# A change to a kernel

A Trainium2 kernel in raw Bass. Each change is traced through the code before it is run; then its result is given, and at the end why.

## The inputs

From the reference program:

~~~python
D_MODEL = 1024
BATCH = 1
SEQ = 1024
DEPTH = 1
DEC_BATCH = 8
DEC_SEQ = 8
PAST_LEN = 512
PAGE_SIZE = 128
DIFF_HEADS = 8
DIFF_HEAD_DIM = 64
DIFF_V_DIM = 2 * DIFF_HEAD_DIM
ROT_DIM = DIFF_HEAD_DIM // 4
ROPE_THETA = 500000.0
Q_BLOCK = 128
RET_HEADS = 4
RET_KEY_DIM = 256
RET_VALUE_DIM = 512
RET_THETA = 10000.0
RET_CHUNK = 128
FFN_HIDDEN = ((8 * D_MODEL // 3 + 255) // 256) * 256
NORM_EPS = 1e-5
NEG_INF = -1e30
DIFF_QK_W = DIFF_HEADS * 2 * DIFF_HEAD_DIM
DIFF_V_W = DIFF_HEADS * DIFF_V_DIM
RET_QK_W = RET_HEADS * RET_KEY_DIM
RET_V_W = RET_HEADS * RET_VALUE_DIM
IN_WIDTHS = (DIFF_QK_W, DIFF_QK_W, DIFF_V_W, RET_QK_W, RET_QK_W, RET_V_W, RET_V_W, D_MODEL, D_MODEL)
IN_W = sum(IN_WIDTHS)
kernel_name = "hybrid_diffattn_retention_decode_step"
F32 = jnp.float32
_drawn_inputs = setup_inputs
def setup_inputs(seed: int = 0) -> dict:
    key = jax.random.key(seed)
    ks = jax.random.split(key, 24)
    n_pages = PAST_LEN // PAGE_SIZE
    n_used = DEC_BATCH * n_pages
    n_phys = n_used + n_used // 4
    page_table = jax.random.permutation(ks[0], n_phys)[:n_used].reshape(DEC_BATCH, n_pages).astype(jnp.int32)
    def nrm(k, shape, scale):
        return scale * jax.random.normal(k, shape, F32)
    return {
        "x_prompt": nrm(ks[1], (BATCH, SEQ, D_MODEL), 1.0),
        "x_sample": nrm(ks[2], (DEC_BATCH, DEC_SEQ, D_MODEL), 1.0),
        "cache_k": nrm(ks[3], (DEPTH, n_phys, PAGE_SIZE, DIFF_HEADS, 2, DIFF_HEAD_DIM), 1.0),
        "cache_v": nrm(ks[4], (DEPTH, n_phys, PAGE_SIZE, DIFF_HEADS, DIFF_V_DIM), 1.0),
        "state_ret": nrm(ks[5], (DEPTH, DEC_BATCH, RET_HEADS, RET_KEY_DIM, RET_VALUE_DIM), 0.5),
        "page_table": page_table,
        "norm_mix_g": 1.0 + nrm(ks[6], (DEPTH, D_MODEL), 0.02),
        "w_in": nrm(ks[7], (DEPTH, D_MODEL, IN_W), D_MODEL ** -0.5),
        "b_gate": nrm(ks[8], (DEPTH, 2 * D_MODEL), 0.02),
        "lambda_q1": nrm(ks[9], (DEPTH, DIFF_HEAD_DIM), 0.1),
        "lambda_k1": nrm(ks[10], (DEPTH, DIFF_HEAD_DIM), 0.1),
        "lambda_q2": nrm(ks[11], (DEPTH, DIFF_HEAD_DIM), 0.1),
        "lambda_k2": nrm(ks[12], (DEPTH, DIFF_HEAD_DIM), 0.1),
        "subln_g": 1.0 + nrm(ks[13], (DEPTH, DIFF_V_DIM), 0.02),
        "w_pa": nrm(ks[14], (DEPTH, DIFF_V_W, D_MODEL), DIFF_V_W ** -0.5),
        "w_pb": nrm(ks[15], (DEPTH, RET_V_W, D_MODEL), RET_V_W ** -0.5),
        "w_o": nrm(ks[16], (DEPTH, D_MODEL, D_MODEL), D_MODEL ** -0.5),
        "norm_ffn_g": 1.0 + nrm(ks[17], (DEPTH, D_MODEL), 0.02),
        "w_gu": nrm(ks[18], (DEPTH, D_MODEL, 2 * FFN_HIDDEN), D_MODEL ** -0.5),
        "w_down": nrm(ks[19], (DEPTH, FFN_HIDDEN, D_MODEL), FFN_HIDDEN ** -0.5),
        "norm_final_g": 1.0 + nrm(ks[20], (D_MODEL,), 0.02),
    }
def setup_inputs(seed=0):
    import zlib
    import numpy as np
    out = dict(_drawn_inputs(seed))
    spreads = {}
    factors = {'b_gate': 8.0,
     'lambda_q1': 8.0,
     'lambda_k1': 8.0,
     'subln_g': 6.538,
     'norm_ffn_g': 4.284,
     'norm_final_g': 2.957}
    for name, (base, spread) in spreads.items():
        noise = np.random.default_rng([zlib.crc32(name.encode()), seed]).standard_normal(out[name].shape)
        drawn = base * np.exp(spread * noise) if base else spread * noise
        out[name] = __import__('jax').numpy.asarray(drawn.astype(out[name].dtype))
    for name, factor in factors.items():
        out[name] = (out[name] * factor).astype(out[name].dtype)
    return out
~~~

## The kernel

This version passes the check below. Parts that the changes do not touch are left out, as marked.

~~~python
import math
from contextlib import ExitStack
import numpy as np
import concourse.bass as bass
from concourse import mybir
F = mybir.dt.float32
R = mybir.dt.float32r
I32 = mybir.dt.int32
BF = mybir.dt.bfloat16
ALU = mybir.AluOpType
ACT = mybir.ActivationFunctionType
AX = mybir.AxisListType
D = 1024
TP = 1024
DB, DS = 8, 8
TS = DB * DS
# ... lines 17 to 100 left out
        self.i, self.per, self.at = i, per, self.n
# ... lines 102 to 112 left out
def hybrid_layer(nc, x_prompt, x_sample, cache_k, cache_v, state_ret, page_table, norm_mix_g, w_in, b_gate,
# ... lines 114 to 172 left out
    psum = ctx.enter_context(nc.psum_tensor("psum", [128, 8, 512], F))
# ... lines 174 to 344 left out
        p, (full, free, bank) = rows(t), norm_banks[tag]
# ... lines 346 to 1039 left out
    s_prob = acc1[:, 5632:5632 + PAST + DS]
# ... lines 1041 to 1048 left out
    v_own = gain[0:DS, 0:D]
# ... lines 1050 to 1076 left out
    class Beside:
# ... lines 1078 to 1080 left out
        def to(self, kg):
            while self.at is not None and self.at < kg:
                self.at = next(self.steps, None)
# ... lines 1084 to 1138 left out
    def sp_kr_decode(sp):
# ... lines 1140 to 1144 left out
        def load_own(s):
            sp.dma_start(v_own, proj[TP + DS * s:TP + DS * (s + 1), VA:VA + D]).then_inc(vo_loaded, 16)
# ... lines 1147 to 1157 left out
        beside = Beside(unit_steps())
        numbers = first_pages
        for s in range(DB):
# ... lines 1161 to 1168 left out
            for p in range(NPG):
                beside.to(at + 5 * p + 2)
# ... lines 1171 to 1174 left out
            beside.to(at + 29)
        beside.to(at + 30)
# ... lines 1177 to 1181 left out
        beside.to(math.inf)
        sp.wait_ge(s_out_t_full, DB)
        sp_load_v(sp, 1)
    def pe_kr_decode(pe):
# ... lines 1186 to 1210 left out
        def scores_new(s):
            for e in range(2):
                for j in range(4):
                    last = nc.tensor.matmul(psum[32 * j:32 * j + 32, SN, 0:DS], queries(4 * e + j),
                                            k_new_t[:, 4 * e + j, s * DS:(s + 1) * DS], start=e == 0, stop=e == 1)
            last.then_inc(s_full, 1)
        def weights(s):
            pe.wait_ge(s_comb_ready, s + 1)
            pe.wait_ge(s_mix_ready, s)
            for b in range(NPG + 1):
                m = 128 if b < NPG else DS
# ... lines 1222 to 1224 left out
        def outputs(s):
# ... lines 1226 to 1228 left out
            for p in range(NPG + 1):
                if p < NPG:
                    pe.wait_ge(pg_loaded[p], 16 * (2 * s + 2))
                for j in range(4):
# ... lines 1233 to 1236 left out
                    else:
                        last = nc.tensor.matmul(out, s_mix_t[0:DS, NPG, 16 * j:16 * j + 16], v_own[:, cols],
# ... lines 1239 to 1270 left out
    def act_kr_decode(act):
# ... lines 1272 to 1282 left out
        beside = Beside(unit_steps())
        for s in range(DB):
            at = dec_kg(s)
            for p in range(NPG):
                beside.to(at + 5 * p)
                page(s, p)
            beside.to(at + 22)
            act.wait_ge(s_max, s + 1)
            act.wait_ge(s_mix_full, s)
            nc.scalar.activation(s_prob, psum[:, ST:ST + 2, :].rearrange("p b n -> p (b n)")[:, 0:PAST + DS],
                                 ACT.Exp, bias=neg_max[0][:, 0:1], accum_out=sums[0][:, 0:1]).then_inc(s_exp, 1)
            beside.to(at + 25)
# ... lines 1295 to 1297 left out
            nc.scalar.copy(s_mix_t[0:DS, NPG, :], psum[0:DS, BM, NPG * TS:(NPG + 1) * TS]).then_inc(s_mix_ready, 1)
            beside.to(at + 29)
# ... lines 1300 to 1302 left out
        beside.to(math.inf)
    def dve_kr_decode(dve):
# ... lines 1305 to 1341 left out
        def widen(s):
            dve.wait_ge(s_full, s)
            for c in range(2):
                r = slice(c * DHD, (c + 1) * DHD)
                wide = q_wide[r, :].rearrange("p (e y) -> p e y", y=144)[:, :, 0:128].rearrange("p e (j x) -> p e j x", x=32)
                last = nc.vector.tensor_scalar(
                    wide[:, :, :, c * DS:(c + 1) * DS],
                    q_new_t[r, :, s * DS:(s + 1) * DS].rearrange("p (e j) t -> p e j t", j=4), DHD ** -0.5, None, ALU.mult)
            last.then_inc(wide_ready, 1)
        beside = Beside(unit_steps())
        widen(0)
        for s in range(DB):
            at = dec_kg(s)
            beside.to(at + 20)
            flat = psum[:, ST:ST + 2, :].rearrange("p b n -> p (b n)")
            dve.wait_ge(s_full, s + 1)
            dstep.done(nc.vector.tensor_tensor(flat[:, PAST:PAST + DS], flat[:, PAST:PAST + DS], comb[:, TS + 2:TS + 2 + DS],
                                               ALU.add))
            dstep.wait(dve)
            nc.vector.tensor_reduce(neg_max[0][:, 0:1], flat[:, 0:PAST + DS], AX.X, ALU.max, negate=True).then_inc(s_max, 1)
# ... lines 1362 to 1368 left out
            beside.to(at + 32)
            dve.wait_ge(s_out_t_full, s + 1)
            for e in range(2):
                last = nc.vector.tensor_scalar(
                    o_new.rearrange("p (j e) t -> p e j t", e=2)[:, e, :, s * DS:(s + 1) * DS],
                    psum[:, BQ, e * 136:e * 136 + 128].rearrange("p (j x) -> p j x", x=32)[:, :, 0:DS], 1.0, None,
# ... lines 1375 to 1380 left out
        beside.to(math.inf)
# ... lines 1382 to 1393 left out
    BT, BO, BU, BR, BG, BN, BA = 0, 1, 2, 3, 4, 6, 7
# ... lines 1395 to 1420 left out
    nqk_t = gain[:, 768:1024].rearrange("p (k n) -> p k n", n=TS)
# ... lines 1422 to 1466 left out
    nt_full = sem("nt_full")
    nt_read = sem("nt_read")
    nq_ready = sem("nq_ready")
# ... lines 1470 to 1474 left out
    nr_full = sem("nr_full")
# ... lines 1476 to 1481 left out
    def row_bank(c):
        return BN if c == CHB - 1 else BR
# ... lines 1484 to 1487 left out
    QUAD_BANKS = (BO, BR, BN, BA)
# ... lines 1489 to 1491 left out
        at = mark if g == 0 else chunk_kg(-(-(mark - 11 - LAG) // BEAT)) + 11
# ... lines 1493 to 1514 left out
    def sp_gates(sp):
# ... lines 1516 to 1547 left out
        def own_rows(g, j, width, col):
            row = TP + 32 * (g % 2) + DS * j
            return proj[row:row + DS, g // 2 * width + col:(g // 2 + 1) * width + col]
        def load_own_keys(g):
# ... lines 1552 to 1555 left out
            for j in range(4):
                sp.dma_start(own_k[32 * j:32 * j + DS, :], own_rows(g, j, RK, KR)).then_inc(own_k_loaded, 16)
        def load_own_values(g):
            sp.wait_ge(nu_full, 8 * g)
            for j in range(4):
                sp.dma_start(own_v[32 * j:32 * j + DS, :], own_rows(g, j, RV, VR)).then_inc(own_v_loaded, 16)
# ... lines 1562 to 1587 left out
                        load_own_values(g + 1)
                    if row % 8 == 5 and x == 9:
                        sp.wait_ge(n_stored, 16 * i)
                        wait_gates(i)
                        sp.dma_start(nr_gate, sample_rows(gates, i)).then_inc(ng_loaded, 16)
                    if row % 8 == 7 and x == 3 and i + 1 < RH:
                        sp_load_qk_inputs(sp, i + 1)
                        sp_load_inputs(sp, i + 1)
                    if row % 8 == 7 and x == 9 and i + 1 < RH:
                        sp_load_own_rows(sp, i + 1)
                    if row % 8 == 7 and x == 11:
                        sp.wait_ge(n_ready, i + 1)
                        sp.dma_start(sample_rows(r_t, i), nr_gate).then_inc(n_stored, 16)
                    if (row, x) == (ROWS - 2, 23):
                        sp.wait_ge(s_a_stored, 16)
                        for j in range(3):
                            sp.wait_ge(ns_stored[j], 16 * 2 * RH)
                        sp_refill(sp, 0, 0)
                        sp_refill(sp, 0, 1)
                    if (row, x) == (ROWS - 1, 9):
                        sp.wait_ge(ns_stored[3], 16 * 2 * RH)
                        sp_refill(sp, 0, 2)
                    if row == ROWS - 1 and x in LOAD_AT:
                        sp_refill(sp, 0, LOAD_AT[x])
            yield 24 * ROWS + 5
            sp.wait_ge(upd_full, 2 * CHB)
            sp.dma_start(edge[:, SG:SG + T], gates[G_A:G_A + 128, :]).then_inc(sg_loaded, 16)
            store_gate(ROWS - 1)
        for s in range(2):
            sp.sem_inc(gate_stored[s], 16)
        sp.wait_ge(a_ready, 2 * DH)
        for j in range(4):
            load_state(0, j)
        load_decay(0)
        load_decay(1)
        load_chunk(0)
        load_values(0)
        load_own_values(0)
        for s in range(2):
            sp.wait_ge(a_stored[s], 16 * DH)
        beside = Beside(gate_steps())
        beside.to(LAG + 2)
        load_chunk(1)
        for c in range(CHB):
            at = chunk_kg(c)
            beside.to(at + 6)
            if c:
                store_rows(c - 1)
            beside.to(at + 10)
            if c + 1 < CHB:
                load_values(c + 1)
            beside.to(at + 12)
            load_gate(c)
            beside.to(at + 14)
            if c % NC == NC - 1:
                sp.wait_ge(state_ready, 2 * c + 2)
                sp.dma_start(ret_prompt[0, 0, c // NC, :, :].rearrange("(k p) e -> p k e", p=128), state).then_inc(
                    state_stored, 16)
            beside.to(at + 16)
            if c + 2 < CHB:
                load_chunk(c + 2)
            if c % NC == 2 and 2 <= c // NC + 1 < RH:
                load_decay(c // NC + 1)
        beside.to(math.inf)
        store_rows(CHB - 1)
        sp.wait_ge(rg_stored, 16 * CHB)
        sp.wait_ge(state_stored, 16 * RH)
        sp.wait_ge(n_stored, 16 * RH)
        for s in range(2):
            sp.wait_ge(gate_stored[s], 16 * (1 + ROWS // 2))
    def pe_gates(pe):
        issued = {"inner": 0, "rows": 0, "quads": 0}
        def sample_piece(row, x):
            g, r = divmod(row, 4)
            i, m = divmod(row, 8)
            if (m, x) == (0, 12):
                pe.wait_ge(n_loaded, 80 * (i + 1) if i else 32)
                pe.wait_ge(n_ready, i)
                for src, a in ((nq_in, 0), (nk_in, KT)):
                    for b in range(KT):
# ... lines 1668 to 1675 stand in the diff
                last.then_inc(nqk_full, 1)
            if (r, x) == (1, 6):
# ... lines 1678 to 1684 stand in the diff
                for b in range(KT):
                    for j in range(4):
                        last = nc.tensor.matmul(psum[32 * j:32 * j + 16, BA, :], q_own[:, b, g % 2 * 4 + j, :],
                                                n_state[j][:, b, :], start=m == 5 and b == 0, stop=b == KT - 1)
                last.then_inc(nr_full, 1)
            if 24 * row + x in QUAD_AT:
                quad = QUAD_AT[24 * row + x]
                of, b = divmod(quad, 2)
                if b == 0:
                    pe.wait_ge(own_ready, of + 2)
                    pe.wait_ge(own_v_loaded, 64 * (of + 1))
                    pe.wait_ge(nr_read, 3 * (of // 2) + (3 if of % 2 else 1))
                pe.wait_ge(rnorm_ready, issued["inner"])
                pe.wait_ge(r_ready, issued["rows"])
                pe.wait_ge(ns_ready, 4 * quad)
                for q, bank in enumerate(QUAD_BANKS):
                    nc.tensor.matmul(psum[:, bank, :], own_k[32 * q:32 * q + DS, b * 128:(b + 1) * 128],
                                     own_v[32 * q:32 * q + DS, :], start=True, stop=True,
                                     tile_position=(32 * q, 0)).then_inc(nu_full, 1)
                issued["quads"] += 1
            if (m, x) == (7, 4):
                pe.wait_ge(nn_ready, i + 1)
                pe.wait_ge(ns_ready, 2 * DB * (i + 1))
                for v in range(VT):
                    last = nc.tensor.transpose(psum[:, BN, v * 128:(v + 1) * 128], nr_rows[:, v * 128:(v + 1) * 128],
                                               ident[:, :])
                last.then_inc(nrr_full, 1)
        def last_row():
            row = ROWS - 1
            w, m, s = W_FM + row // 4, row % 4, row // 4 % 2
            for k in range(KD):
                for c, (a, width) in enumerate(CHUNKS):
                    q = 3 * row + c
                    if k == 0 and c == 1:
                        pe.wait_ge(ns_ready, 2 * DB * RH)
                    elif k == 0:
                        pe.wait_ge(bank_free, RING + G_FM + gate_holder(q) + 1)
                    sample_piece(row, 3 * k + c)
                    for n, (wt, x) in enumerate(((w_h, xt_h1), (w_h, xt_l1), (w_l, xt_h1))):
                        last = nc.tensor.matmul(psum[:, gate_bank(q), 0:width], wt[s][:, k, m * 128:(m + 1) * 128],
                                                x[:, k, a:a + width], start=k == 0 and n == 0, stop=k == KD - 1 and n == 2)
                    if k == KD - 1:
                        last.then_inc(bank_full, 1)
                    elif c == 2:
                        last.then_inc(xt_free, 1)
                    yield
        def gate_groups():
            for q in range(3 * ROWS - 3):
                row, c = divmod(q, 3)
                w, m, s, (a, width) = W_FM + row // 4, row % 4, row // 4 % 2, CHUNKS[c]
                if q == 0:
                    pe.wait_ge(out_read, STEPS)
                elif q == 1:
                    pe.wait_ge(x_read, len(X_ORDER) - 1)
                else:
                    pe.wait_ge(bank_free, RING + G_FM + q - 1)
                for k in range(KD):
                    sample_piece(row, 8 * c + k)
                    if m == 0 and c == 0 and k % 4 == 0:
                        pe.wait_ge(w_split, split_count(w, k // 4))
                    for n, (wt, x) in enumerate(((w_h, xt_h1), (w_h, xt_l1), (w_l, xt_h1))):
                        last = nc.tensor.matmul(psum[:, BG + q % 2, 0:width], wt[s][:, k, m * 128:(m + 1) * 128],
                                                x[:, k, a:a + width], start=k == 0 and n == 0, stop=k == KD - 1 and n == 2)
                    if k == KD - 1:
                        last.then_inc(bank_full, 1)
                    yield
            yield from last_row()
        groups = gate_groups()
        def gate(n):
            for _ in range(n):
                next(groups)
        def transposes(c):
            pe.wait_ge(rc_loaded, 32 * (c + 1))
            pe.wait_ge(pt_ready, c)
            for x, a in ((rq_in, 0), (rk_in, KT)):
                for k in range(KT):
                    last = nc.tensor.transpose(psum[:, BT, (a + k) * 128:(a + k + 1) * 128], x[:, k * 128:(k + 1) * 128],
                                               ident[:, :])
            last.then_inc(rt_full, 1)
        def products(c):
# ... lines 1765 to 1826 left out
    def act_gates(act):
        def sample_piece(row, x):
            g, r = divmod(row, 4)
            i, m = divmod(row, 8)
            if (m, x) == (0, 14):
                act.wait_ge(nt_full, i + 1)
# ... lines 1833 to 1835 left out
                nc.scalar.copy(nqk_t, psum[:, BN, 0:2 * KT * TS].rearrange("p (k n) -> p k n", n=TS)).then_inc(nt_read, 1)
# ... lines 1837 to 1857 left out
                                     psum[:, gate_bank(q), 0:width], ACT.Sigmoid)
                nc.scalar.copy(edge[:, row % 2 * T + a:row % 2 * T + a + width],
                               psum[:, gate_bank(q), 0:width]).then_inc(sg_ready, 1)
                act.wait_ge(sg_ready, q + 1)
                act.sem_inc(bank_free, 1)
            else:
                if c == 0:
                    act.wait_ge(gate_stored[row % 2], 16 * (row // 2 + 1))
                    if row == 16:
                        act.wait_ge(gate_mul, 48)
                        act.wait_ge(const_loaded, 48)
                nc.scalar.activation(edge[:, row % 2 * T + a:row % 2 * T + a + width], psum[:, gate_bank(q), 0:width],
                                     ACT.Sigmoid, bias=bias[:, row - 16:row - 15]).then_inc(bank_free, 1)
                if c == 2:
                    act.wait_ge(bank_free, RING + G_FM + q + 1)
                    act.sem_inc(gate_ready, 1)
        def gate_steps():
            for row in range(ROWS):
                for x in range(24):
                    yield 24 * row + x
                    if x % 8 == 0 and (row or x) and (row < ROWS - 1 or x == 0):
                        unit(3 * row + x // 8 - 1)
                    sample_piece(row, x)
                    if row == ROWS - 1 and x in HIGH_AT:
                        act_refill(act, 0, HIGH_AT.index(x))
            yield 24 * ROWS
            for c in range(3):
                unit(3 * ROWS - 3 + c)
            act_refill(act, 0, KD - 1)
        beside = Beside(gate_steps())
        def chunk_t(c):
            act.wait_ge(rt_full, c + 1)
            act.wait_ge(ro_full, c)
            nc.scalar.copy(qk_t, psum[:, BT, :].rearrange("p (k n) -> p k n", n=128)).then_inc(rt_read, 1)
        def chunk_decay(c):
            i = c // NC
            act.wait_ge(rd_loaded[i % 2], 16 * (i // 2 + 1))
            act.wait_ge(rc_loaded, 32 * (c + 1))
            act.wait_ge(upd_full, 2 * c)
            nc.scalar.activation(k_dec_high, rk_in, ACT.Copy, scale=decay[i % 2][:, 129:130]).then_inc(kv_split, 1)
        def values_high(c):
            act.wait_ge(rv_loaded, 16 * (c + 1))
            act.wait_ge(kv_split, 4 * c + 2)
            nc.scalar.copy(rv_high, rv_in).then_inc(kv_split, 1)
        beside.to(LAG - 7)
        chunk_t(0)
        chunk_decay(0)
        beside.to(LAG - 3)
        values_high(0)
        for c in range(CHB):
            at = chunk_kg(c)
            beside.to(at + 4)
            act.wait_ge(ro_full, c + 1)
            act.wait_ge(rr_full, c)
            act.wait_ge(rvar_ready, c - 1 if c else 0)
            nc.scalar.activation(r_rows, psum[:, BO, :], ACT.Square, scale=decay[c // NC % 2][:, 128:129],
                                 accum_out=r_sq[c % 2]).then_inc(rsq_ready, 1)
            if c + 1 < CHB:
                beside.to(at + 9)
                chunk_decay(c + 1)
                beside.to(at + 11)
                chunk_t(c + 1)
                beside.to(at + 13)
                values_high(c + 1)
        beside.to(math.inf)
    def dve_root(dve, z, seed):
        v, y = root_v, root_y
        dstep.wait(dve)
        dstep.done(nc.vector.tensor_scalar(seed, v.bitcast(I32), 1, None, ALU.logical_shift_right))
        dstep.wait(dve)
        dstep.done(nc.vector.tensor_scalar(y.bitcast(I32), seed, -1.0, float(0x5f3759df), ALU.mult, ALU.add))
        dstep.wait(dve)
        for c in (-3.0, -12.0, -768.0):
            dstep.done(nc.vector.scalar_tensor_tensor(z, y, v, y, ALU.mult, ALU.mult))
            dstep.wait(dve)
            dstep.done(nc.vector.scalar_tensor_tensor(y, z, c, y, ALU.add, ALU.mult))
            dstep.wait(dve)
        dstep.done(nc.vector.tensor_scalar(y, y, -1.0 / 8192.0, None, ALU.mult))
        dstep.wait(dve)
    def dve_gates(dve):
        def sample_piece(row, x):
            g, r = divmod(row, 4)
            i, m = divmod(row, 8)
            if (m, x) == (0, 16):
                dve.wait_ge(nt_read, i + 1)
                dve.wait_ge(n_loaded, 80 * (i + 1))
                dve.wait_ge(nr_full, 2 * i)
                for b in range(KT):
# ... lines 1946 to 1957 stand in the diff
                    last = nc.vector.tensor_tensor(
                        np_t.rearrange("p (j r) -> p j r", r=32)[:, :, 8 * h:8 * h + 8],
                        psum[0:TS, BN, 32 * h:32 * h + 32].rearrange("p (j t) -> p j t", t=DS),
                        n_decay[:, 32 * h:32 * h + 32].rearrange("p (j t) -> p j t", t=DS), ALU.mult)
                last.then_inc(np_ready, 1)
            if 24 * row + x - 1 in QUAD_AT:
                quad = QUAD_AT[24 * row + x - 1]
                of, b = divmod(quad, 2)
                dve.wait_ge(rd_loaded[of // 2 % 2], 16 * (of // 4 + 1))
                dve.wait_ge(nr_full, of + 1)
                for q, bank in enumerate(QUAD_BANKS):
                    dve.wait_ge(nu_full, 4 * quad + q + 1)
                    s = n_state[q][:, b, :]
                    nc.vector.scalar_tensor_tensor(s, s, decay[of // 2 % 2][:, 131:132], psum[:, bank, :], ALU.mult,
                                                   ALU.add).then_inc(ns_ready, 1)
            if (m, x) == (5, 9):
# ... lines 1974 to 1980 stand in the diff
                nc.vector.tensor_scalar(nr_rows, nr_rows, root_y, None, ALU.mult).then_inc(nn_ready, 1)
                dve.wait_ge(nn_ready, i + 1)
            if (m, x) == (7, 6):
                dve.wait_ge(nrr_full, i + 1)
                dve.wait_ge(ng_loaded, 16 * (i + 1))
                turned = psum[:, BN, :].rearrange("p (v j r) -> p v j r", v=VT, r=32)
                for h in range(2):
                    rows_h = nr_gate[:, :, 32 * h:32 * h + 32].rearrange("p v (j t) -> p v j t", t=DS)
                    last = nc.vector.tensor_tensor(rows_h, turned[:, :, :, 8 * h:8 * h + 8], rows_h, ALU.mult)
                last.then_inc(n_ready, 1)
        def unit(q):
            row, c = divmod(q, 3)
            a, width = CHUNKS[c]
            raw = edge[:, row % 2 * T + a:row % 2 * T + a + width]
            dve.wait_ge(sg_ready, q + 1)
            nc.vector.tensor_tensor(raw, raw, edge[:, SG0 + 384 * (q % 2):SG0 + 384 * (q % 2) + width],
                                    ALU.mult).then_inc(gate_mul, 1)
            if c == 2:
                dve.wait_ge(gate_mul, q + 1)
                dve.sem_inc(gate_ready, 1)
        def gate_steps():
            for row in range(ROWS):
                for x in range(24):
                    yield 24 * row + x
                    if x % 8 == 0 and 0 < 3 * row + x // 8 <= 48:
                        unit(3 * row + x // 8 - 1)
                    sample_piece(row, x)
                    if row == ROWS - 1 and x in LOW_AT:
                        dve_refill(dve, 0, LOW_AT.index(x))
        dve.wait_ge(a_ready, 2 * DH)
        dve.wait_ge(bank_full, G_FM)
        for s in range(2):
            dve.wait_ge(a_stored[s], 16 * DH)
        dstep.done(nc.vector.memset(q_own, 0.0))
        nc.vector.memset(own_k, 0.0).then_inc(own_ready, 1)
        dstep.wait(dve)
        beside = Beside(gate_steps())
        def between(c):
            i = c // NC
            dve.wait_ge(rd_loaded[i % 2], 16 * (i // 2 + 1))
            dve.wait_ge(qk_full, c + 1)
            dve.wait_ge(ro_full, c)
            dstep.done(nc.vector.tensor_tensor(p_t, psum[:, BT, 0:128], decay[i % 2][:, 0:128], ALU.mult))
            dstep.done(nc.vector.tensor_tensor(p_high, psum[:, BT, 0:128], decay[i % 2][:, 0:128], ALU.mult))
            dstep.wait(dve)
            nc.vector.tensor_tensor(p_low, p_t, p_high.bitcast(F), ALU.subtract).then_inc(pt_ready, 1)
        def keys_low(c):
            i = c // NC
            dve.wait_ge(kv_split, 4 * c + 1)
            nc.vector.scalar_tensor_tensor(k_dec_low, rk_in, decay[i % 2][:, 129:130], k_dec_high.bitcast(F), ALU.mult,
                                           ALU.subtract).then_inc(kv_split, 1)
        def values_low(c):
            dve.wait_ge(kv_split, 4 * c + 3)
            nc.vector.tensor_tensor(rv_low, rv_in, rv_high.bitcast(F), ALU.subtract).then_inc(kv_split, 1)
        def new_state(c, k):
            i, n = divmod(c, NC)
            dve.wait_ge(upd_full, 2 * c + k + 1)
            dve.wait_ge(ro_full, c + 1)
            if n == 0:
                dve.wait_ge(state_stored, 16 * i)
                last = nc.vector.tensor_copy(state[:, k, :], psum[:, BU, :])
            else:
                last = nc.vector.scalar_tensor_tensor(state[:, k, :], state[:, k, :], decay[i % 2][:, 130:131],
                                                      psum[:, BU, :], ALU.mult, ALU.add)
            last.then_inc(state_ready, 1)
        def gated(c):
            dve.wait_ge(rr_full, c + 1)
            dve.wait_ge(rg_loaded, 16 * (c + 1))
            slot = r_gate.rearrange("p b n -> p (b n)")
            nc.vector.tensor_tensor(slot, psum[:, row_bank(c), :], slot, ALU.mult).then_inc(r_ready, 1)
        def normalise(c):
            dve.wait_ge(rsq_ready, c + 1)
            dstep.done(nc.vector.tensor_scalar(root_v, r_sq[c % 2], 1.0 / RV, EPS, ALU.mult, ALU.add))
            z, seed = psum[:, BR, 0:1], psum[:, BR, 1:2]
            dve_root(dve, z, seed.bitcast(I32))
            dve.sem_inc(rvar_ready, 1)
            nc.vector.tensor_scalar(r_rows, psum[:, BO, :], decay[c // NC % 2][:, 128:129], root_y, ALU.mult,
                                    ALU.mult).then_inc(rnorm_ready, 1)
        beside.to(LAG - 5)
        keys_low(0)
        beside.to(LAG - 3)
        between(0)
        beside.to(LAG - 2)
        values_low(0)
        for c in range(CHB):
            at = chunk_kg(c)
            beside.to(at + 4)
# ... lines 2068 to 2074 stand in the diff
            if c + 1 < CHB:
                beside.to(at + 11)
                keys_low(c + 1)
                beside.to(at + 14)
                values_low(c + 1)
                beside.to(at + 16)
                between(c + 1)
        beside.to(math.inf)
        gated(CHB - 1)
        dve_refill(dve, 0, KD - 1)
    def xin(n, width):
        if n < NT:
            return gain[:, 0:width] if n % 2 == 0 else edge[:, T:T + width]
        return edge[:, 0:width] if n % 2 else edge[:, T:T + width]
    h_keep = nc.dram_tensor("h_keep", [T, D], F).ap()
    READ_BY = {"A11": "c11", "S2": "u2", "A12": "c11", "S3": "u3", "S1": "u4", "A22": "c21", "S4": "c12"}
    def fast_no(n, name):
        return 7 * (n - FRONT) + OPERANDS[False].index(name)
    s1_sum, s2_sum = (gain[:, 512 * i:512 * (i + 1)].rearrange("p (k n) -> p k n", n=128) for i in range(2))
    part_a, part_b = edge[:, 0:HT], edge[:, HT:T]
    def part_c(n):
        return edge[:, T * (1 + n % 2):T * (1 + n % 2) + HT]
    def part_d(n):
        return edge[:, T * (1 + n % 2) + HT:T * (2 + n % 2)]
    def halves(x):
        return x.rearrange("p (c n) -> p c n", c=2)
    def both(n, name):
        bank = 2 * (fast_no(n, name) % 4)
        return psum[:, bank:bank + 2, 0:HC]
    def op_h(o):
        return w_h[0][:, o % SLOTS, :].rearrange("p (k n) -> p k n", n=128)
    def op_l(o):
        return w_l[0][:, o % SLOTS, :].rearrange("p (k n) -> p k n", n=128)
    def op_source(n, name):
        if name in ("S1", "S2"):
            return s1_sum if name == "S1" else s2_sum
        up, h = {"A11": (0, 0), "A12": (0, 1), "A21": (1, 0), "A22": (1, 1), "S3": (1, 0), "S4": (0, 1)}[name]
        return stage[h][:, :, 256 * up + 128 * (n % 2):256 * up + 128 * (n % 2) + 128]
    def t_piece(t, k, low):
        i = 4 * (t - 1) + k
        if low:
            return tail_r[:, 2 * HT + HT * i:2 * HT + HT * (i + 1)]
        if i >= 14:
            return tail_r[:, HT * (i - 14):HT * (i - 13)]
        x = (w_h if i < 7 else w_l)[1][:, :, :].rearrange("p k n -> p (k n)")
        return x[:, HT * (i % 7):HT * (i % 7 + 1)]
    def t_sum(t, k):
        i = 4 * (t - 1) + k
        return tail_f[:, 2 * HT + HT * i:2 * HT + HT * (i + 1)]
    def x_piece(name, k, low):
        if name[0] == "T":
            return t_piece(int(name[1]), k, low)
        kb, half = k + 4 * (name[1] == "2"), name[2] == "2"
        return (xt_l2 if low else xt_h2)[:, kb, HT * half:HT * (half + 1)]
    T_SUM_AT = {(0, "g"): 0, (0, "h"): 1, (1, "g"): 2, (1, "h"): 3}
    T_LOW_AT = {(0, "h"): 0, (1, "g"): 1, (1, "h"): 2, (2, "g"): 3}
    def stage_loads(n):
        return W_GU * 32 + 64 * (n // 2 + 1)
    def op_after(q):
        o = q + SLOTS
        for n in range(PAIRS):
            if operand(n) <= o < operand(n + 1):
                return n, OPERANDS[plain(n)][o - operand(n)]
        return None
    m_source = [edge[:, 0:T], edge[:, T:2 * T], gain[:, :]]
    SG = 2 * T
    G_M, G_O, G_O1 = banks_before(W_PA), banks_before(W_O), banks_before(W_O) + NT
    G_GU, G_DN = banks_before(W_GU), banks_before(W_DN)
    N_MERGE = 3
    UNITS = D // 128
    O1_ORDER = []
    for t in range(NT + 2):
        O1_ORDER += [("O", t)] * (t < NT) + [("N", t - 2, b) for b in range(2) if t >= 2]
    def o1_place(*what):
        return G_O1 + O1_ORDER.index(what)
    xin_loaded = [sem(f"xin_loaded{s}") for s in range(3)]
    xh_ready = sem("xh_ready")
    xt_ready = sem("xt_ready")
    xt_free = sem("xt_free")
    sg_loaded = sem("sg_loaded")
# ... lines 2155 to 2700 left out
def tables():
    f = np.float32
    pos = np.concatenate([np.arange(TP), np.tile(np.arange(DS) + PAST, DB)]).astype(f)
# ... lines 2704 to 2718 left out
    tok = i % DS
    new = np.arange(TS)
    comb = (np.arange(TS)[None, :] == ((i // 32 + i % 32 // 16 * 4) * DS + tok)[:, None]).astype(f)
    own = np.where(np.arange(DS)[None, :] <= tok[:, None], 0.0, NEG)
    comb = np.concatenate([comb, (i // DS % 2 == 0)[:, None], (i // DS % 2 == 1)[:, None], own], 1).astype(f)
# ... lines 2724 to 2729 left out
    nrel = new[None, :] % DS - new[:, None] % DS
    same = new[None, :] // DS == new[:, None] // DS
    for h in range(RH):
# ... lines 2733 to 2736 left out
        ret[h, :, 131] = np.exp(DS * lg[h])
        ret[h, :, 132] = np.exp((DS - 1 - i % DS) * lg[h]) * k_scale
        ret_new[h, :, 0:TS] = np.where(same & (nrel >= 0), np.exp(lg[h] * np.maximum(nrel, 0)), 0) * k_scale
        qdec[h] = np.exp((new % DS + 1) * lg[h])[None, :]
# ... lines 2741 to 2746 left out
_OUTS = [(1, TP, D), (DB, DS, D), (1, 1, TP, DH, 2, DHD), (1, 1, TP, DH, DV), (1, 1, RH, RK, RV),
         (1, DB, DS, DH, 2, DHD), (1, DB, DS, DH, DV), (1, DB, RH, RK, RV)]
# ... lines 2749 to 2762 left out
~~~

## The check

Each version is built for the chip and then run in the instruction-level simulator with its race detector on. The run must end, and the outputs must be finite and agree with the reference within bounds. A version can fail by a data race, a semaphore race, a deadlock, NaN or inf, wrong values, a read of memory that it has not written, or a refusal by the build. The simulator fills memory that was never written with NaN and refuses most reads of bytes that still belong to an earlier tile.

## Change 1, to the kernel above

~~~diff
--- before.py
+++ after.py
@@ -1668,8 +1668,9 @@
                         last = nc.tensor.transpose(psum[:, BN, (a + b) * TS:(a + b + 1) * TS],
                                                    src[:, b * 128:(b + 1) * 128], ident[0:TS, 0:TS])
                 last.then_inc(nt_full, 1)
-            if (m, x) == (0, 17):
+            if (m, x) == (0, 20):
                 pe.wait_ge(nt_read, i + 1)
+                pe.wait_ge(nq_ready, i + 1)
                 for b in range(KT):
                     last = nc.tensor.matmul(psum[0:TS, BN, 0:TS], nqk_t[:, KT + b, :], nqk_t[:, b, :], start=b == 0,
                                             stop=b == KT - 1)
@@ -1678,7 +1679,6 @@
                 pe.wait_ge(ns_ready, 8 * g)
                 if m == 1:
                     pe.wait_ge(np_ready, i + 1)
-                    pe.wait_ge(nq_ready, i + 1)
                     nc.tensor.matmul(psum[:, BA, :], np_t, nv_in, start=True, stop=False)
                 for j in range(4):
                     pe.wait_ge(ns_loaded[j], 16 * (g + 1))
@@ -1946,12 +1946,11 @@
                     for h in range(2):
                         last = nc.vector.tensor_tensor(
                             q_own[:, b, 4 * h:4 * h + 4, 8 * h:8 * h + 8],
-                            nqk_t[:, b, 32 * h:32 * h + 32].rearrange("p (j t) -> p j t", t=DS),
+                            psum[:, BN, b * TS + 32 * h:b * TS + 32 * h + 32].rearrange("p (j t) -> p j t", t=DS),
                             n_qdec[:, 32 * h:32 * h + 32].rearrange("p (j t) -> p j t", t=DS), ALU.mult)
                 last.then_inc(nq_ready, 1)
-            if (m, x) == (0, 20):
+            if (m, x) == (0, 23):
                 dve.wait_ge(nqk_full, i + 1)
-                dve.wait_ge(nq_ready, i + 1)
                 dstep.done(nc.vector.memset(np_t, 0.0))
                 dstep.wait(dve)
                 for h in range(2):
@@ -1974,7 +1973,7 @@
                 dve.wait_ge(nr_full, 2 * (i + 1))
                 dve.wait_ge(nr_read, 3 * i + 1)
                 nc.vector.tensor_tensor(nr_rows, nr_rows, psum[:, BA, :], ALU.add).then_inc(nr_read, 1)
-            if (m, x) == (5, 15):
+            if (m, x) == (5, 19):
                 dve.wait_ge(nr_read, 3 * i + 3)
                 dstep.done(nc.vector.tensor_scalar(root_v, nr_var, 1.0 / RV, EPS, ALU.mult, ALU.add))
                 dve_root(dve, root_z, root_seed)
@@ -2068,7 +2067,7 @@
             if c:
                 gated(c - 1)
             new_state(c, 0)
-            beside.to(at + 7)
+            beside.to(at + 6 if at % 8 == 2 else at + 7)
             normalise(c)
             beside.to(at + 9)
             new_state(c, 1)
~~~

### Trace

1. Hunks in order.
   - PE `sample_piece`: the score product into `psum[0:TS, BN, 0:TS]` moves from (0,17) to (0,20) and gains `pe.wait_ge(nq_ready, i + 1)`.
   - PE (1,6): the same wait is removed when m == 1.
   - DVE (0,16): the scaled queries read `psum[:, BN, b * TS + ...]` instead of `nqk_t`.
   - DVE masked product `np_t`: moves from (0,20) to (0,23) and loses its `nq_ready` wait.
   - DVE root for `nr_var`: moves from (5,15) to (5,19).
   - DVE chunk loop: `normalise(c)` goes to `at + 6` when `at % 8 == 2`.

2. Are the new BN bytes written, and are they the right ones? PE transposes queries to columns (a+b)*TS with a = 0, and keys with a = KT. With KT = 2, b = 0 and 1 give columns 0..127 on all 128 partitions. ACT's copy into `nqk_t` maps column k*64+n to `[k, n]`, so index b is the same block. For b=1, h=1 the slice is columns 96..127, in step with `n_qdec[:, 32:64]`. The operand is legal: one PSUM tensor input, and VectorE reads PSUM.

3. Does DVE read BN against ACT or PE? ACT's copy carries `nt_read`, and DVE runs `dve.wait_ge(nt_read, i + 1)` first. ACT has therefore finished, and so have the transposes behind `nt_full`. The Trainium skill says a collision counts per bank and quadrant, even read against read, so this wait is needed, and it is present.

4. Does the PE product overwrite BN too early? It writes columns 0..63, which DVE reads for b=0. The added `nq_ready` wait reaches i+1 only with the last q_own instruction, and the VectorE queue is strict FIFO. For i=0 the wait is 1, for i=2 it is 3, for i=3 it is 4. Every trip is ordered.

5. BN is now held until DVE's (0,23). Can a quad product, which uses BN through `QUAD_BANKS`, fall inside? `QUAD_AT` is only partly printed, so the semaphores must decide. For i=1, PE at (7,4) waits `ns_ready` 32, so all eight quads of i=0 and i=1 have been issued and consumed by then. Quad 8 (of=4) waits `nr_read` 7. That needs the first increment of i=2, which can follow only `nr_full` from row 17, x=6. No quad can therefore run in row 16. The same holds for rows 0, 8 and 24. `row_bank` gives BN only for the last chunk, whose rows use comes after row 24. The (7,6) read of BN is covered by PE's `n_ready` wait at (0,12).

6. Removed waits. At (1,6), q_own is read after the same PE queue passed `nq_ready` at (0,20), so nothing is lost. DVE's old wait is no longer needed: BN is guarded by `nqk_full`, which now itself follows `nq_ready`. `np_ready` is still issued before PE's (1,6) wait.

7. Can the new wait close a cycle? PE at 20 needs DVE 16, which needs ACT 14, which needs PE 12. DVE at 23 needs PE 20, the same gap of three as before. For a cycle, DVE chunk work due by 16 would have to need PE work issued after 20. PE's chunk placement is left out. Printed places such as `new_state` at at+4 and ACT's square at at+4 show consumers scheduled behind their producers.

8. `normalise` at at+6 precedes a gate `unit` where DVE still has one (`3 * row + x // 8 <= 48`), since (at+6) is then a multiple of 8. Is rsq ready? ACT issues the square at at+4 after `ro_full` c+1 and `rr_full` c. DVE has already passed both, in `new_state(c,0)` and `gated(c-1)`. The `rvar_ready` c-1 wait was met by earlier trips. ACT needs nothing from the skipped unit.

9. Does the early `normalise` clobber BR? `gated(c-1)` reads BR earlier on DVE. A quad on PE waits `rnorm_ready` for all issued inner products. A quad whose DVE half sat at at+6, with inner c already issued, would have deadlocked in the old order, so no such half stands between the old and new places. `z` and `seed` meet no pending quad.

10. Root at (5,19): the wait `nr_read` 3i+3 stays, and PE's (7,4) waits `nn_ready` i+1, more than a row later. `root_v` and `root_y` are shared with `normalise` on one FIFO queue with `dstep` waits. The storage of `root_z` and `root_seed` is left out. A quad of odd `of` waits only `nr_read`, so that storage is a residual doubt.

11. No fault is found. The riskiest access is DVE's direct read of BN, closed by `nt_read` before it and by the PE `nq_ready` wait after it. The forecast is a pass, with doubt left on the unseen schedule.

Verdict before the run: it passes the check (chance of passing: 86 in 100).

### Result

The version passed the check.

## Why change 1 passed

A near version failed with a data race:

~~~text
PsumBankConflict: PSUM bank conflict (core 0): DVE READ(psum) and the earlier Activation READ(psum) both use PSUM bank 6, partitions 0-31, and nothing orders them: the earlier instruction is Activation instruction #634 and engine DVE is only synchronized with Activation instructions through #633.
Prior Instruction I-20842 : ACT TensorCopy wait:S[a_stored1]>=128 out=[dt.float32@gain_set+768:[[1088, 128], [1, 256]]] in=[dt.float32@psum_set+3072:[[4096, 128], [1, 256]]]  update:S[nt_read]++1
[cut]
~~~

From that version to this one:

~~~diff
--- before.py
+++ after.py
@@ -1939,6 +1939,6 @@
             g, r = divmod(row, 4)
             i, m = divmod(row, 8)
-            if (m, x) == (0, 15):
-                dve.wait_ge(nt_full, i + 1)
+            if (m, x) == (0, 16):
+                dve.wait_ge(nt_read, i + 1)
                 dve.wait_ge(n_loaded, 80 * (i + 1))
                 dve.wait_ge(nr_full, 2 * i)
~~~

The riskiest spot is DVE's direct read of `psum[:, BN, ...]` into `q_own`. ACT reads the same bank in `nc.scalar.copy(nqk_t, psum[:, BN, 0:2 * KT * TS]...)`, and the skill's PSUM page says two engines on one bank and quadrant collide even when both only read.

In the passing version `dve.wait_ge(nt_read, i + 1)` stands before that read. ACT's copy carries `.then_inc(nt_read, 1)`, so DVE starts only after the copy has completed.

The near version waited instead on `nt_full`, at (0,15). That shows only that PE's transposes are done, and ACT waits for the same `nt_full` at (0,14). The two readers were therefore unordered. The message names exactly this pair: DVE READ(psum) on bank 6 (`BN` is 6) against the ACT copy that updates `nt_read`, with DVE synchronized only through Activation #633 while the copy is #634.

On the other side, PE's next write to BN waits `pe.wait_ge(nq_ready, i + 1)`, which the last `q_own` product raises. DVE's read of the score product that PE writes there waits `nqk_full`. The score bank is thus handed from PE to ACT to DVE to PE to DVE in sequence.

The trace in hindsight. The forecast was right. Step 3 decided it: it named the read-against-read collision and the `nt_read` wait that closes it; step 4 closed the later PE write. One phrase of the trace is too narrow: step 10 says a quad of odd `of` waits only `nr_read`, but the printed code has quads wait `own_ready`, `own_v_loaded`, `rnorm_ready`, `r_ready` and `ns_ready` as well. None of these is `nn_ready`, so the doubt stated there stands. No other printed fact contradicts the trace. Steps 5, 7, 8, 9 and 10 rested in part on left-out lines: the `QUAD_AT` table, the PE chunk order and the storage of `root_z` and `root_seed`. Step 9's argument from the old order's not deadlocking is an inference. The pass settles, for the simulator, that the moved `normalise`, the later root and the removed `nq_ready` waits neither hang nor race there. It settles nothing about the chip.

To carry over. When an engine is changed to read a PSUM bank directly while another engine still copies from that bank, check for a wait on that copy's completion, since a wait on the writer alone leaves the two reads unordered and reads collide too.
